# A change to a kernel

A Trainium2 kernel in Tile. Each change is traced through the code before it is run; then its result is given, and at the end why.

## The inputs

From the reference program:

~~~python
D_MODEL = 1024
BATCH = 1
SEQ = 512
DEPTH = 1
GRID_W = 64
CTX_LEN = 256
N_MIX_GROUPS = 4
D_GROUP = D_MODEL // N_MIX_GROUPS
D_MIX = N_MIX_GROUPS * D_GROUP
A_HEADS = 4
A_QK = 32
A_V = D_GROUP // A_HEADS
Q_BLOCK = 128
ROPE_BASE = 10000.0
B_HEADS = 4
B_DIM = D_GROUP // B_HEADS
WIN_R = 8
WIN_C = 16
POOL_SIZES = (2, 4, 8, 16)
POOL_CH = D_GROUP // len(POOL_SIZES)
HY_CH = D_GROUP
HY_ORDER = 2
HY_SHORT = 3
HY_BANDS = 16
HY_EMB = 1 + 2 * HY_BANDS
HY_HIDDEN = 64
HY_SIN_FREQ = 1.0
HY_MIN_DECAY = math.log(1e-2) / 1.5
HY_MAX_DECAY = math.log(1e-2) / 0.3
D_IN = 2 * A_HEADS * 2 * A_QK + A_HEADS * A_V + 3 * B_HEADS * B_DIM + D_GROUP + (HY_ORDER + 1) * HY_CH
N_EXPERTS = 16
N_EXPERT_GROUPS = 4
TOPK_GROUPS = 1
TOP_K = 2
D_EXPERT = 512
EPS = 1e-6
kernel_name = 'hybrid_diffusion_parallel_heads_moe'
F32 = jnp.float32
_drawn_inputs = setup_inputs
def setup_inputs(seed: int = 0) -> dict:
    key = jax.random.key(seed)
    ks = iter(jax.random.split(key, 40))
    def nrm(shape, s):
        return s * jax.random.normal(next(ks), shape, F32)
    return {
        'x': nrm((BATCH, SEQ, D_MODEL), 1.0),
        'c': nrm((BATCH, D_MODEL), 1.0),
        'ctx': nrm((BATCH, CTX_LEN, D_MODEL), 1.0),
        'c_ctx': nrm((D_MODEL,), 1.0),
        'norm1_g': 1.0 + nrm((DEPTH, D_MODEL), 0.1),
        'norm2_g': 1.0 + nrm((DEPTH, D_MODEL), 0.1),
        'ada_w': nrm((DEPTH, D_MODEL, 6 * D_MODEL), 0.5 * D_MODEL ** -0.5),
        'ada_b': nrm((DEPTH, 6 * D_MODEL), 0.02),
        'w_in': nrm((DEPTH, D_MODEL, D_IN), D_MODEL ** -0.5),
        'w_out': nrm((DEPTH, D_MIX, D_MODEL), D_MIX ** -0.5),
        'a_lambda': nrm((DEPTH, 4, A_QK), 0.1),
        'a_subln_g': 1.0 + nrm((DEPTH, A_V), 0.1),
        'b_rpb': nrm((DEPTH, B_HEADS, 2 * WIN_R - 1, 2 * WIN_C - 1), 0.1),
        'pool_w': nrm((DEPTH, len(POOL_SIZES), POOL_CH, POOL_CH), POOL_CH ** -0.5),
        'pool_scale': 1.0 + nrm((DEPTH, D_GROUP), 0.1),
        'hy_short_w': nrm((DEPTH, HY_SHORT, (HY_ORDER + 1) * HY_CH), 0.5),
        'hy_short_b': nrm((DEPTH, (HY_ORDER + 1) * HY_CH), 0.02),
        'hy_f_w1': nrm((DEPTH, HY_EMB, HY_HIDDEN), HY_EMB ** -0.5),
        'hy_f_b1': nrm((DEPTH, HY_HIDDEN), 0.1),
        'hy_f_w2': nrm((DEPTH, HY_HIDDEN, HY_HIDDEN), HY_HIDDEN ** -0.5),
        'hy_f_b2': nrm((DEPTH, HY_HIDDEN), 0.1),
        'hy_f_w3': nrm((DEPTH, HY_HIDDEN, HY_ORDER * 2 * HY_CH), HY_HIDDEN ** -0.5),
        'hy_f_b3': nrm((DEPTH, HY_ORDER * 2 * HY_CH), 0.1),
        'hy_skip': nrm((DEPTH, HY_ORDER, HY_CH), 0.5),
        'router_w': nrm((D_MODEL, N_EXPERTS), D_MODEL ** -0.5),
        'router_b': nrm((N_EXPERTS,), 0.01),
        'moe_w1': nrm((DEPTH, N_EXPERTS, D_MODEL, D_EXPERT), D_MODEL ** -0.5),
        'moe_w3': nrm((DEPTH, N_EXPERTS, D_MODEL, D_EXPERT), D_MODEL ** -0.5),
        'moe_w2': nrm((DEPTH, N_EXPERTS, D_EXPERT, D_MODEL), D_EXPERT ** -0.5),
        'final_g': 1.0 + nrm((D_MODEL,), 0.1),
    }
def setup_inputs(seed=0):
    import zlib
    import numpy as np
    out = dict(_drawn_inputs(seed))
    spreads = {}
    factors = {'a_lambda': 8.0, 'b_rpb': 32.416, 'a_subln_g': 3.203, 'pool_scale': 3.227}
    for name, (base, spread) in spreads.items():
        noise = np.random.default_rng([zlib.crc32(name.encode()), seed]).standard_normal(out[name].shape)
        drawn = base * np.exp(spread * noise) if base else spread * noise
        out[name] = jnp.asarray(drawn.astype(out[name].dtype))
    for name, factor in factors.items():
        out[name] = (out[name] * factor).astype(out[name].dtype)
    return out
~~~

## The kernel

This version passes the check below. Parts that the changes do not touch are left out, as marked.

~~~python
import math
from contextlib import ExitStack
import concourse.bass as bass
import concourse.tile as tile
from concourse import mybir
from concourse._compat import with_exitstack
F32 = mybir.dt.float32
F32R = mybir.dt.float32r
I32 = mybir.dt.int32
AF = mybir.ActivationFunctionType
ALU = mybir.AluOpType
AX = mybir.AxisListType
PSUM = bass.MemoryType.PSUM
DRAM = bass.MemoryType.DRAM
S = 512
CTX = 256
D = 1024
NE = 16
EPS = 1e-6
NX = 2
NXMAX = 7
NT = NE + NXMAX
BIG = 1.0e30
TWO_PI_INV = 1.0 / (2.0 * math.pi)
MAGIC = 12582912.0
PI_A = 6.28125
PI_B = 0.0019350051879882812
PI_C = 3.0199159819567e-07
PI_MAX = 3.1415925
C_ID, C_ROT, C_BONE, C_ONES, C_LT = 0, 128, 256, 384, 512
C_IOTA = 640
C_TOK = 768
C_E16 = 772
C_G4 = 788
C_TILE = 792
NC_A = 816
W_WIN = (0, 8, 24, 32)
@with_exitstack
def tile_hybrid_block(ctx, tc, ins, out, dbg=None):
    nc = tc.nc
    V, A, G, T, SY = nc.vector, nc.scalar, nc.gpsimd, nc.tensor, nc.sync
    cst = ctx.enter_context(tc.tile_pool(name="cst", bufs=1))
    blk = ctx.enter_context(tc.tile_pool(name="blk", bufs=1))
    dr = ctx.enter_context(tc.tile_pool(name="dr", bufs=1, space=DRAM))
    NRAW = 4
    def work(shape, dt, name, bufs=2):
        n = 4 * math.prod(shape[1:])
        for size, tag, cnt in ((128, "w0", 16), (2048, "w2", 10), (4096, "w4", 12), (8192, "b8", 12)):
            if n <= size:
                return blk.tile(shape, dt, tag=tag, name=name, bufs=cnt)
    b8 = work
    def f(ap):
        return ap.bitcast(F32)
    def split(hi, lo, src):
        A.copy(hi, src)
        V.tensor_sub(lo, src, f(hi))
    def mm3(ps, a, b, start, stop):
        T.matmul(ps, a[0], b[0], start=start, stop=False)
        T.matmul(ps, a[0], b[1], start=False, stop=False)
        T.matmul(ps, a[1], b[0], start=False, stop=stop)
    ca = cst.tile([128, NC_A], F32, name="ca")
    SY.dma_start(ca, ins["ca"])
    ident = ca[:, C_ID:C_ID + 128]
    rotp = ca[:, C_ROT:C_ROT + 128]
    bone = ca[:, C_BONE:C_BONE + 128]
    ones = ca[:, C_ONES:C_ONES + 128]
    ltri = ca[:, C_LT:C_LT + 128]
    iota = ca[:, C_IOTA:C_IOTA + 128]
    tokid = ca[:, C_TOK:C_TOK + 4]
    e16 = ca[:, C_E16:C_E16 + 16]
    g4 = ca[:, C_G4:C_G4 + 4]
    tcol = ca[:, C_TILE:C_TILE + NT]
    vec = cst.tile([128, ins["vec"].shape[1]], F32, name="vec")
    SY.dma_start(vec, ins["vec"])
    n1g, adab, shw, shb, psc, sub_g = (vec[:, 0:8], vec[:, 8:24], vec[:, 24:42], vec[:, 42:48],
                                       vec[:, 48:50], vec[:, 50:51])
    lamv = vec[:, 51:179]
    rbias = vec[:, 179:195]
    cvec = cst.tile([128, 8, 2], F32, name="cvec")
    SY.dma_start(cvec, ins["cc"])
    rw = cst.tile([128, 8, 16], F32, name="rw")
    SY.dma_start(rw, ins["rw"])
    epsb = cst.tile([128, 1], F32, name="epsb")
    V.memset(epsb, EPS)
    w1s = cst.tile([33, 64], F32, name="w1s")
    G.dma_start(w1s, ins["hw1"])
    w2s = cst.tile([64, 66], F32, name="w2s")
    G.dma_start(w2s, ins["hw2"])
    xd, cd = ins["x"], ins["ctx"]
    yd = dr.tile([NT * 128, 1024], F32, name="yd")
    z0 = work([128, 1024], F32, "z0")
    V.memset(z0, 0.0)
    for i in range(NE + NX, NT):
        G.dma_start(yd[i * 128:(i + 1) * 128, :], z0)
    raw_q = []
    def chunk(src, name):
        t = blk.tile([128, 2048], F32, tag="raw", name=name, bufs=NRAW)
        SY.dma_start(t, src)
        return t
    p1 = ExitStack()
    ps = p1.enter_context(tc.tile_pool(name="ps", bufs=8, space=PSUM))
    def bank(name, shape=(128, 512)):
        return ps.tile(list(shape), F32, tag="b", name=name)
    zt = work([33, 512], F32, "zt", 1)
    G.dma_start(zt, ins["zt"])
    w3s = work([65, 1024], F32, "w3s", 1)
    G.dma_start(w3s, ins["hw3"])
    dec = b8([128, 4, 256], F32, "dec")
    G.dma_start(dec, ins["dec"])
    def sine(dst, p, bias):
        u = work([64, 512], F32, "su", 1)
        k = work([64, 512], F32, "sk", 1)
        V.tensor_scalar(u, p, bias, None, op0=ALU.add)
        V.tensor_scalar(k, u, TWO_PI_INV, MAGIC, op0=ALU.mult, op1=ALU.add)
        V.tensor_scalar(k, k, MAGIC, None, op0=ALU.subtract)
        V.scalar_tensor_tensor(u, k, -PI_A, u, op0=ALU.mult, op1=ALU.add)
        V.scalar_tensor_tensor(u, k, -PI_B, u, op0=ALU.mult, op1=ALU.add)
        V.scalar_tensor_tensor(u, k, -PI_C, u, op0=ALU.mult, op1=ALU.add)
        V.tensor_scalar(u, u, PI_MAX, -PI_MAX, op0=ALU.min, op1=ALU.max)
        A.activation(dst, u, AF.Sin)
    h1 = work([64, 512], F32, "h1", 1)
    h2 = work([65, 512], F32, "h2", 1)
    V.memset(h2[64:65, :], 1.0)
    p = bank("f1", (64, 512))
    T.matmul(p, w1s, zt, start=True, stop=True)
    sine(h1, p, w2s[:, 64:65])
    p = bank("f2", (64, 512))
    T.matmul(p, w2s[:, 0:64], h1, start=True, stop=True)
    sine(h2[0:64, :], p, w2s[:, 65:66])
    hh = [b8([128, 2, 2, 2, 256], F32, f"hh{i}") for i in range(2)]
    ss = bank("ss")
    for j in range(4):
        sq = work([128, 2, 2, 256], F32, "sq", 1)
        for n in range(2):
            p = bank("f3")
            T.matmul(p, h2[:, j * 128:(j + 1) * 128], w3s[:, n * 512:(n + 1) * 512], start=True, stop=True)
            V.tensor_tensor(hh[j // 2][:, j % 2, n], p.rearrange("p (a c) -> p a c", a=2),
                            dec[:, j, None, :].to_broadcast([128, 2, 256]), op=ALU.mult)
        A.activation(sq, hh[j // 2][:, j % 2], AF.Square)
        for dd in range(2):
            T.matmul(ss, ones, sq[:, :, dd, :], start=(j == 0 and dd == 0), stop=(j == 3 and dd == 1))
    V.memset(hh[0][0:1, 0, :, 1, :], 0.0)
    rn = work([128, 2, 256], F32, "rn", 1)
    A.activation(rn, ss.rearrange("p (n c) -> p n c", n=2), AF.Sqrt, bias=epsb)
    V.reciprocal(rn, rn)
    V.tensor_scalar_mul(rn, rn, 1.0 / 512.0)
    skp = work([128, 2, 256], F32, "skp", 1)
    G.dma_start(skp, ins["skip"].partition_broadcast(128))
    V.tensor_scalar_mul(skp, skp, 1.0 / 512.0)
    hsp = {}
    for nm in ("s", "d"):
        hsp[nm] = [b8([128, 4, 2, 256], F32R, f"h{nm}{q}") for q in ("h", "l")]
    for j in range(4):
        for nm, op in (("s", ALU.add), ("d", ALU.subtract)):
            t = work([128, 2, 256], F32, "hsd")
            V.tensor_tensor(t, hh[j // 2][:, j % 2, :, 0, :], hh[j // 2][:, j % 2, :, 1, :], op=op)
            split(hsp[nm][0][:, j], hsp[nm][1][:, j], t)
    def load_fwd(ft):
        t = [work([128, 2, 4, 128], F32R, f"fwd{q}") for q in range(2)]
        for q in range(2):
            G.dma_start(t[q], ins["dftf"][:, ft, q])
        return t
    def load_inv(par):
        t = [work([128, 2, 2, 256], F32R, f"inv{q}") for q in range(2)]
        for q in range(2):
            G.dma_start(t[q], ins["dfti"][:, par, q])
        return t
    kd_ = dr.tile([2, 2, 128, 4, 256], F32, name="kspec")
    for ft in range(2):
        fw = load_fwd(ft)
        pk = []
        for m in range(4):
            p = bank("fk")
            for st in range(2):
                j = (m % 2) * 2 + st
                src = hsp["s" if m < 2 else "d"]
                mm3(p, [w[:, st, m, :] for w in fw], [w[:, j] for w in src], st == 0, st == 1)
            t = work([128, 2, 256], F32, f"fk{m}", 1)
            V.tensor_tensor(t, p.rearrange("p (n c) -> p n c", n=2), rn, op=ALU.mult)
            if m == 0:
                V.tensor_add(t, t, skp)
            pk.append(t)
        for n in range(2):
# ... lines 184 to 187 left out
            G.tensor_sub(k[:, 3, :], pk[3][:, n], pk[2][:, n])
            SY.dma_start(kd_[n, ft], k)
    sl = cst.tile([128, 8, 2], F32, name="sl")
    A.activation(sl, cvec, AF.Silu)
# ... lines 192 to 199 left out
    md = cst.tile([128, 16, 2], F32, name="md")
    V.tensor_tensor(md, pm.rearrange("p (a b) -> p a b", b=2), adab[:, :, None].to_broadcast([128, 16, 2]), op=ALU.add)
    m1 = cst.tile([128, 8, 2], F32, name="m1")
    V.tensor_scalar_add(m1, md[:, 8:16, :], 1.0)
    V.tensor_tensor(m1, m1, n1g[:, :, None].to_broadcast([128, 8, 2]), op=ALU.mult)
    def rstd_of(dst, ssq, n):
        A.activation(dst, ssq, AF.Sqrt, scale=1.0 / n, bias=epsb)
        V.reciprocal(dst, dst)
# ... lines 208 to 231 left out
    def wchunk(name, g):
        t = chunk(ins[name][g], name)
        hi = work([128, 2048], F32R, "wh")
        lo = work([128, 2048], F32R, "wl")
        split(hi, lo, t)
        return hi, lo
    def proj_T(g, with_ctx, use):
        w = [t.rearrange("p (k n) -> p k n", k=8) for t in wchunk("w_in", g)]
# ... lines 240 to 251 left out
    def proj_N(g, use):
        w = [t.rearrange("p (k n) -> p k n", k=8) for t in wchunk("w_in", g)]
        for j in range(6):
            p = bank("pn", (128, 256))
            for k in range(8):
                a = ([hT[q][k // 4][:, k % 4, j * 128:(j + 1) * 128] for q in range(2)] if j < 4 else
                     [hC[q][:, k, (j - 4) * 128:(j - 3) * 128] for q in range(2)])
                mm3(p, a, [t[:, k, :] for t in w], k == 0, k == 7)
            use(j, p)
    mix = [b8([128, 2, 2, 512], F32R, f"mix{g}") for g in range(0)]
    mixs = {}
    def mixt(kt_):
        if kt_ // 2 not in mixs:
            mixs[kt_ // 2] = b8([128, 2, 2, 512], F32R, f"mix{kt_ // 2}")
        return [mixs[kt_ // 2][:, q, kt_ % 2, :] for q in range(2)]
    x1T = work([128, 4, 256], F32, "x1T")
    x2c = work([128, 2, 512], F32, "x2c")
    vt = b8([128, 2, 4, 256], F32R, "vt")
    def short_conv(u, g, m, pl):
        hb = work([128, 512], F32, "hb")
        A.copy(hb.rearrange("p (r c) -> p c r", r=8), pl.rearrange("p (c r) -> p c r", r=8))
        ct = g * 2 + m
        A.activation(u, hb, AF.Identity, scale=shw[:, 6 + ct:7 + ct], bias=shb[:, ct:ct + 1])
        V.scalar_tensor_tensor(u[:, 1:512], hb[:, 0:511], shw[:, ct:ct + 1], u[:, 1:512], op0=ALU.mult, op1=ALU.add)
        V.scalar_tensor_tensor(u[:, 0:511], hb[:, 1:512], shw[:, 12 + ct:13 + ct], u[:, 0:511], op0=ALU.mult,
                               op1=ALU.add)
    def tr_time(u):
        p = bank("ut")
        uu = u.rearrange("p (s q) -> p s q", q=2)
        for j in range(4):
            T.transpose(p[:, j * 128:(j + 1) * 128], uu[:, (j % 2) * 128:(j % 2) * 128 + 128, j // 2], ident)
        return p.rearrange("p (j c) -> p j c", j=4)
    def use_v(m, pl, pc):
        u = work([128, 512], F32, "hu")
        short_conv(u, 2, m, pl)
        p = tr_time(u)
        split(vt[:, 0, :, m * 128:(m + 1) * 128], vt[:, 1, :, m * 128:(m + 1) * 128], p)
    def use_x1(m, pl, pc):
        u = work([128, 512], F32, "hu")
        short_conv(u, 0, m, pl)
        p = tr_time(u)
        A.copy(x1T[:, :, m * 128:(m + 1) * 128], p)
    def use_x2(m, pl, pc):
        short_conv(x2c[:, m, :], 1, m, pl)
# ... lines 296 to 298 left out
    def spectra(n, src):
        ys = []
        for ft in range(2):
            fwd = load_fwd(ft)
            K = work([128, 4, 256], F32, "kt")
            SY.dma_start(K, kd_[n, ft])
            pe, po = bank("pe"), bank("po")
            for par, pp in ((0, pe), (1, po)):
# ... lines 307 to 337 left out
            ys.append(y)
        return ys
    ys = spectra(0, vt)
    zt2 = b8([128, 2, 4, 256], F32R, "zt2")
# ... lines 342 to 376 left out
    def use_pool(m, pl, pc):
        PAD = 8
# ... lines 379 to 407 left out
    lr = cst.tile([128, 4], F32, name="lr")
# ... lines 409 to 415 left out
    qd = dr.tile([2, 256, 512], F32, name="qd")
    kd = dr.tile([2, 256, 768], F32, name="kd")
    def use_aqk(dst):
        def use(m, pl, pc):
# ... lines 420 to 429 left out
            n = 512
            if pc is not None:
                split(qs[:, 0, 512:], qs[:, 1, 512:], pc)
                n = 768
            for i in range(2):
                SY.dma_start(dst[i, m * 128:(m + 1) * 128, :], f(qs[:, i, :n]))
        return use
    proj_T(1, True, use_aqk(kd))
    proj_T(0, False, use_aqk(qd))
    avs = [b8([128, 6, 256], F32R, f"av{q}") for q in ("h", "l")]
    def use_av(j, p):
        split(avs[0][:, j, :], avs[1][:, j, :], p)
    proj_N(2, use_av)
    bqd = dr.tile([128, 2, 2, 512], F32, name="bqd")
    bkd = dr.tile([128, 2, 2, 768], F32, name="bkd")
    bvd = dr.tile([2, 768, 256], F32, name="bvd")
    def use_bk(m, pl, pc):
        t = work([128, 2, 768], F32R, "aqs", 1)
        split(t[:, 0, :512], t[:, 1, :512], pl)
        split(t[:, 0, 512:], t[:, 1, 512:], pc)
        SY.dma_start(bkd[:, :, m, :], f(t[:]))
    def use_bq(m, pl, pc):
        q = work([128, 512], F32, "aq")
        A.activation(q, pl, AF.Copy, scale=0.125)
        t = work([128, 2, 768], F32R, "aqs", 1)
        split(t[:, 0, :512], t[:, 1, :512], q)
        SY.dma_start(bqd[:, :, m, :], f(t[:, :, :512]))
    def use_bv(j, p):
        t = work([128, 2, 256], F32R, "bvs")
        split(t[:, 0], t[:, 1], p)
        SY.dma_start(bvd[:, j * 128:(j + 1) * 128, :].rearrange("q p c -> p q c"), f(t[:]))
    proj_T(4, True, use_bk)
    proj_T(3, False, use_bq)
    proj_N(5, use_bv)
    proj_T(6, False, use_pool)
    p1.close()
    p2 = ExitStack()
    ps3 = p2.enter_context(tc.tile_pool(name="ps3", bufs=1, space=PSUM))
    ps2 = p2.enter_context(tc.tile_pool(name="ps2", bufs=5, space=PSUM))
    def bank2(name, shape=(128, 512)):
        return ps2.tile(list(shape), F32, tag="b", name=name)
    sc = 32 ** -0.5
    for hp in range(2):
        os_ = work([128, 512], F32, "oA")
        for hh_ in range(2):
# ... lines 475 to 477 left out
            for cmp in range(2):
                r0 = h * 64 + cmp * 32
                for i, (qi, ki) in enumerate(((0, 0), (1, 0), (0, 1))):
                    SY.dma_start(f(qs[i * 32:(i + 1) * 32, cmp, :]), qd[qi, r0:r0 + 32, :])
                    SY.dma_start(f(ks[i * 32:(i + 1) * 32, cmp, :]), kd[ki, r0:r0 + 32, :])
            po = bank2("poA")
            for qp in range(2):
                aT = [work([128, 6, 256], F32R, f"aT{q}", 1) for q in range(2)]
                for qq in range(2):
                    qt = qp * 2 + qq
                    s3 = ps3.tile([128, 1536], F32, tag="s3", name="s3")
# ... lines 489 to 529 left out
        mh, ml = mixt(hp)
        split(mh, ml, os_)
    bq = b8([128, 2, 2, 512], F32R, "bq")
    SY.dma_start(f(bq[:]), bqd)
    bk = [b8([128, 2, 768], F32R, f"bk{q}") for q in range(2)]
    bv = [b8([128, 6, 256], F32R, f"bv{q}") for q in range(2)]
    bvx = b8([128, 2, 3, 256], F32R, "bvx")
    for q in range(2):
        SY.dma_start(f(bk[q][:]), bkd[:, q])
        SY.dma_start(f(bv[q][:]), bvd[q].rearrange("(j p) c -> p j c", p=128))
        SY.dma_start(f(bvx[:, q]), bvd[q, 64:448, :].rearrange("(j p) c -> p j c", p=128))
    for hp in range(2):
        os_ = work([128, 512], F32, "oA")
        for hh_ in range(2):
            h = hp * 2 + hh_
            rr = slice(hh_ * 64, hh_ * 64 + 64)
            bias = b8([128, 4, 256], F32, "bias")
            SY.dma_start(bias, ins["bias"][h])
            eT = [b8([128, 4, 512], F32R, f"eT{q}") for q in range(2)]
            po = bank2("poB")
            for qt in range(4):
                p = bank2("sB")
                w0 = W_WIN[qt] * 8
                for (o0, k0) in ((0, w0), (256, 512)):
                    mm3(p[:, o0:o0 + 256], [bq[rr, q, hp, qt * 128:(qt + 1) * 128] for q in range(2)],
                        [bk[q][rr, hp, k0:k0 + 256] for q in range(2)], True, True)
                e = work([128, 512], F32, "eB")
                mx = work([128, 1], F32, "mxB")
                V.tensor_add(e[:, :256], p[:, :256], bias[:, qt, :])
                A.copy(e[:, 256:], p[:, 256:])
                V.tensor_reduce(mx, e, axis=AX.X, op=ALU.max)
                V.tensor_scalar_mul(mx, mx, -1.0)
                l = work([128, 1], F32, "lB")
                A.activation(e, e, AF.Exp, bias=mx, accum_out=l)
                V.reciprocal(l, l)
                V.tensor_scalar_mul(e, e, l)
                p = bank2("tB")
                for i in range(4):
                    T.transpose(p[:, i * 128:(i + 1) * 128], e[:, i * 128:(i + 1) * 128], ident)
                pv = p.rearrange("p (c q) -> p c q", q=128)
                sl_ = slice(qt * 128, qt * 128 + 128)
                split(eT[0][:, :, sl_], eT[1][:, :, sl_], pv)
            cs_ = slice(hp * 128, hp * 128 + 128)
            for i in range(2):
                T.matmul(po, bv[0][:, 4 + i, cs_], eT[0][:, 2 + i, :], start=(i == 0), stop=False)
                T.matmul(po, bv[0][:, 4 + i, cs_], eT[1][:, 2 + i, :], start=False, stop=False)
                T.matmul(po, bv[1][:, 4 + i, cs_], eT[0][:, 2 + i, :], start=False, stop=False)
            for qt in range(4):
                sl_ = slice(qt * 128, qt * 128 + 128)
                for i in range(2):
                    if qt in (0, 3):
                        vv_ = [bv[q][:, (0 if qt == 0 else 2) + i, cs_] for q in range(2)]
                    else:
                        vv_ = [bvx[:, q, qt - 1 + i, cs_] for q in range(2)]
                    mm3(po[:, sl_], vv_, [eT[q][:, i, sl_] for q in range(2)], False, qt == 3 and i == 1)
            A.copy(os_[rr, :], po[rr, :])
        mh, ml = mixt(2 + hp)
        split(mh, ml, os_)
    rowd = dr.tile([4, 1024], F32, name="rowd")
    for i in range(2):
        acc = b8([128, 2048], F32, "acc")
        for k in range(8):
            t = chunk(ins["ada2"][i, k], "ad2")
            if k == 0:
                V.tensor_scalar_mul(acc, t, sl[:, k, 0:1])
            else:
                V.scalar_tensor_tensor(acc, t, sl[:, k, 0:1], acc, op0=ALU.mult, op1=ALU.add)
        ab = b8([1, 2048], F32, "ab")
        SY.dma_start(ab, ins["adab2"][i:i + 1, :])
        V.tensor_add(acc[0:1, :], acc[0:1, :], ab)
        row = b8([1, 4, 512], F32, "row")
        for q in range(4):
            p = bank2("mr", (1, 512))
            T.matmul(p, ones[:, 0:1], acc[:, q * 512:(q + 1) * 512], start=True, stop=True)
            A.copy(row[:, q, :], p)
        SY.dma_start(rowd[2 * i:2 * i + 2, :], row)
    def brow(i, name):
        t = work([128, 1024], F32, name)
        SY.dma_start(t, rowd[i].partition_broadcast(128))
        return t
    g1b = brow(0, "g1b")
    xl = [b8([128, 2, 1024], F32, f"xl{i}") for i in range(2)]
    for i in range(2):
        SY.dma_start(xl[i], xd[i * 256:(i + 1) * 256, :].rearrange("(j p) d -> p j d", p=128))
    hld = dr.tile([512, 1024], F32, name="hld")
    for half in range(2):
        w = [wchunk("w_out", half * 2 + i) for i in range(2)]
        for j in range(4):
            p = bank2("pw")
            for k in range(8):
                wv = [w[k // 4][q].rearrange("p (k n) -> p k n", k=4)[:, k % 4, :] for q in range(2)]
                mm3(p, [mixt(k)[q][:, j * 128:(j + 1) * 128] for q in range(2)], wv, k == 0, k == 7)
            t = work([128, 512], F32, "mo")
            V.tensor_mul(t, p, g1b[:, half * 512:(half + 1) * 512])
            xv = xl[j // 2][:, j % 2, half * 512:(half + 1) * 512]
            V.tensor_add(xv, xv, t)
    lg = cst.tile([128, 4, 16], F32, name="lg")
    sh2b, sc2b = brow(1, "sh2b"), brow(2, "sc2b")
    n2b = work([128, 1024], F32, "n2b", 1)
    SY.dma_start(n2b, ins["n2g"].partition_broadcast(128))
    V.scalar_tensor_tensor(sc2b, sc2b, 1.0, n2b, op0=ALU.add, op1=ALU.mult)
    for j in range(4):
        xv = xl[j // 2][:, j % 2, :]
        s1 = work([128, 1024], F32, "xsq", 1)
        r = work([128, 1], F32, "xr", 4)
        A.activation(s1, xv, AF.Square, accum_out=r)
        rstd_of(r, r, 1024.0)
        hl = work([128, 1024], F32, "xin", 4)
        V.scalar_tensor_tensor(hl, xv, r, sc2b, op0=ALU.mult, op1=ALU.mult)
        V.tensor_add(hl, hl, sh2b)
        SY.dma_start(hld[j * 128:(j + 1) * 128, :], hl)
        plg = bank2("plg", (128, 16))
        for g in range(2):
            p = bank2("tH")
            for i in range(4):
                k = g * 4 + i
                T.transpose(p[:, i * 128:(i + 1) * 128], hl[:, k * 128:(k + 1) * 128], ident)
            ht = work([128, 4, 128], F32, "htr")
            A.copy(ht, p.rearrange("p (c q) -> p c q", q=128))
            for i in range(4):
                k = g * 4 + i
                T.matmul(plg, ht[:, i, :], rw[:, k, :], start=(k == 0), stop=(k == 7))
        A.copy(lg[:, j, :], plg)
    def small(shape, name, dt=F32):
        return cst.tile(shape, dt, name=name)
    mx = small([128, 4, 1], "r_mx")
    V.tensor_reduce(mx, lg, axis=AX.X, op=ALU.max)
    sco = small([128, 4, 16], "r_sc")
    V.tensor_tensor(sco, lg, mx.to_broadcast([128, 4, 16]), op=ALU.subtract)
    A.activation(sco, sco, AF.Exp)
    V.tensor_reduce(mx, sco, axis=AX.X, op=ALU.add)
    V.reciprocal(mx, mx)
    V.tensor_tensor(sco, sco, mx.to_broadcast([128, 4, 16]), op=ALU.mult)
    sel = small([128, 4, 16], "r_sel")
    V.tensor_tensor(sel, sco, rbias[:, None, :].to_broadcast([128, 4, 16]), op=ALU.add)
    s5 = sel.rearrange("p j (g a b) -> p (j g) a b", a=2, b=2)
    hi2 = small([128, 16, 2], "r_hi")
    lo2 = small([128, 16, 2], "r_lo")
    V.tensor_tensor(hi2, s5[:, :, :, 0], s5[:, :, :, 1], op=ALU.max)
    V.tensor_tensor(lo2, s5[:, :, :, 0], s5[:, :, :, 1], op=ALU.min)
    t1 = small([128, 16], "r_t1")
    t2 = small([128, 16], "r_t2")
    gs = small([128, 4, 4], "r_gs")
    gsf = gs.rearrange("p j g -> p (j g)")
    V.tensor_tensor(t1, hi2[:, :, 0], hi2[:, :, 1], op=ALU.min)
    V.tensor_tensor(t2, lo2[:, :, 0], lo2[:, :, 1], op=ALU.max)
    V.tensor_tensor(t1, t1, t2, op=ALU.max)
    V.tensor_tensor(t2, hi2[:, :, 0], hi2[:, :, 1], op=ALU.max)
    V.tensor_tensor(gsf, t1, t2, op=ALU.add)
    def first_max(dst, src, w, wt, n):
        m = small([128, 4, 1], "fm_m" + dst.tensor.name)
        V.tensor_reduce(m, src, axis=AX.X, op=ALU.max)
        V.tensor_tensor(dst, src, m.to_broadcast([128, 4, n]), op=ALU.is_equal)
        V.tensor_tensor(dst, dst, wt[:, None, :].to_broadcast([128, 4, n]), op=ALU.mult)
        V.tensor_reduce(m, dst, axis=AX.X, op=ALU.max)
        V.tensor_tensor(dst, dst, m.to_broadcast([128, 4, n]), op=ALU.is_equal)
    gm = small([128, 4, 4], "r_gm")
    first_max(gm, gs, None, g4, 4)
    sm = small([128, 4, 16], "r_sm")
    gmb = small([128, 4, 4], "r_gmb")
    V.tensor_scalar(gmb, gm, BIG, BIG, op0=ALU.mult, op1=ALU.subtract)
    s4 = lambda t: t.rearrange("p j (g a) -> p (j g) a", a=4)
    V.tensor_tensor(s4(sm), s4(sel), gm.rearrange("p j (g o) -> p (j g) o", o=1).to_broadcast([128, 16, 4]), op=ALU.mult)
    V.tensor_tensor(s4(sm), s4(sm), gmb.rearrange("p j (g o) -> p (j g) o", o=1).to_broadcast([128, 16, 4]), op=ALU.add)
    oh = [small([128, 4, 16], f"r_oh{k}") for k in range(2)]
    first_max(oh[0], sm, None, e16, 16)
    V.scalar_tensor_tensor(sm.rearrange("p j e -> p (j e)"), oh[0].rearrange("p j e -> p (j e)"), -2.0 * BIG,
                           sm.rearrange("p j e -> p (j e)"), op0=ALU.mult, op1=ALU.add)
    first_max(oh[1], sm, None, e16, 16)
    gate = small([128, 4, 2], "r_gate")
    tt = small([128, 4, 16], "r_tt")
    for k in range(2):
        V.tensor_mul(tt, oh[k], sco)
        V.tensor_reduce(gate[:, :, k:k + 1], tt, axis=AX.X, op=ALU.add)
    gsum = small([128, 4, 1], "r_gsum")
    V.tensor_tensor(gsum, gate[:, :, 0:1], gate[:, :, 1:2], op=ALU.add)
    V.reciprocal(gsum, gsum)
    V.tensor_tensor(gate, gate, gsum.to_broadcast([128, 4, 2]), op=ALU.mult)
    M = small([128, 4, 16], "r_M")
    V.tensor_add(M, oh[0], oh[1])
    pc_ = bank2("pcnt", (128, 128))
    T.matmul(pc_[:, 0:64], ltri, M.rearrange("p j e -> p (j e)"), start=True, stop=True)
    T.matmul(pc_[:, 64:128], ones, M.rearrange("p j e -> p (j e)"), start=True, stop=True)
    cn = small([128, 2, 4, 16], "r_cn")
    V.tensor_copy(cn, pc_.rearrange("p (a j e) -> p a j e", a=2, j=4))
    pos, tot = cn[:, 0], cn[:, 1]
    for j in range(1, 4):
        V.tensor_add(pos[:, j, :], pos[:, j, :], tot[:, j - 1, :])
        V.tensor_add(tot[:, j, :], tot[:, j, :], tot[:, j - 1, :])
    cnt = tot[:, 3, :]
    nx = small([128, 16], "r_nx")
    V.tensor_scalar(nx, cnt, 128.5, None, op0=ALU.is_gt)
    for th in (256.5, 384.5):
        V.scalar_tensor_tensor(nx, cnt, th, nx, op0=ALU.is_gt, op1=ALU.add)
    xi = small([128, 16], "r_xi")
    zz = small([128, 16], "r_zz")
    V.memset(zz, 0.0)
    V.tensor_tensor_scan(xi, nx, zz, 0.0, op0=ALU.add, op1=ALU.add)
    xb = small([128, 16], "r_xb")
    V.tensor_sub(xb, xi, nx)
    eb = small([128, 16], "r_eb")
    V.tensor_scalar(eb, e16, -128.0, 16.0 * 128.0, op0=ALU.mult, op1=ALU.add)
    off = small([128, 16], "r_off")
    V.tensor_scalar(off, xb, 128.0, 128.0 * (NE - 1), op0=ALU.mult, op1=ALU.add)
    V.tensor_sub(off, off, eb)
    slot = small([128, 4, 16], "r_slot")
    V.tensor_scalar(slot, pos, 127.5, None, op0=ALU.is_gt)
    V.tensor_tensor(slot, slot, off[:, None, :].to_broadcast([128, 4, 16]), op=ALU.mult)
    V.tensor_add(slot, slot, pos)
    V.tensor_tensor(slot, slot, eb[:, None, :].to_broadcast([128, 4, 16]), op=ALU.add)
    sk = small([128, 4, 2], "r_sk")
    for k in range(2):
        V.tensor_mul(tt, oh[k], slot)
        V.tensor_reduce(sk[:, :, k:k + 1], tt, axis=AX.X, op=ALU.add)
    ski = small([128, 4, 2], "r_ski", I32)
    V.tensor_copy(ski, sk)
    s128 = small([128, 4, 2], "r_s128")
    sti = small([128, 4, 2], "r_sti", I32)
    srow = small([128, 4, 2], "r_srow")
    V.tensor_scalar(sti, ski, 7, None, op0=ALU.arith_shift_right)
    V.tensor_copy(s128, sti)
    V.scalar_tensor_tensor(srow, s128, -128.0, sk, op0=ALU.mult, op1=ALU.add)
    pid = bank2("pid", (128, NT))
    first = True
    for j in range(4):
        for k in range(2):
            ohp = work([128, 128], F32, "ohp")
            V.tensor_scalar(ohp, iota, srow[:, j, k:k + 1], None, op0=ALU.is_equal)
            oht = work([128, NT], F32, "oht")
            V.tensor_scalar(oht, tcol, s128[:, j, k:k + 1], tokid[:, j:j + 1], op0=ALU.is_equal, op1=ALU.mult)
            T.matmul(pid, ohp, oht, start=first, stop=(j == 3 and k == 1))
            first = False
    ids = small([128, NT], "r_ids", I32)
    V.tensor_copy(ids, pid)
    xe = small([128, NXMAX], "r_xe")
    xc = small([128, 16], "r_xc")
    for i in range(NXMAX):
        V.tensor_scalar(xc, xi, float(i) + 0.5, None, op0=ALU.is_lt)
        V.tensor_reduce(xe[:, i:i + 1], xc, axis=AX.X, op=ALU.add)
    V.tensor_scalar_min(xe, xe, 15.0)
    wi = small([128, NXMAX, 6], "r_wi")
    for i in range(6):
        V.tensor_scalar(wi[:, :, i], xe, 768.0, 128.0 * i, op0=ALU.mult, op1=ALU.add)
    V.tensor_tensor(wi, wi, tokid[:, 0:1, None].to_broadcast([128, NXMAX, 6]), op=ALU.add)
    wix = small([128, NXMAX, 6], "r_wix", I32)
    V.tensor_copy(wix, wi)
    nxi = small([128, 1], "r_nxi", I32)
    V.tensor_copy(nxi, xi[:, 15:16])
    p2.close()
    p3 = ExitStack()
    ps4 = p3.enter_context(tc.tile_pool(name="ps4", bufs=1, space=PSUM))
    mw = ins["moe_w"]
    mwr = mw.rearrange("e c p n -> (e c p) n")
    def expert_tile(tix, e, xix):
        xg = work([128, 1024], F32, "xin", 4)
        G.indirect_dma_start(out=xg, out_offset=None, in_=hld[:, :],
                             in_offset=bass.IndirectOffsetOnAxis(ap=ids[:, tix:tix + 1], axis=0))
        xT = [b8([128, 8, 128], F32R, f"xT{q}") for q in range(2)]
        for g in range(2):
            p = ps4.tile([128, 4, 128], F32, tag="tp", name="tpx", bufs=2)
            for i in range(4):
                k = g * 4 + i
                T.transpose(p[:, i, :], xg[:, k * 128:(k + 1) * 128], ident)
            split(xT[0][:, g * 4:g * 4 + 4, :], xT[1][:, g * 4:g * 4 + 4, :], p)
        w = []
        for c in range(6):
            if e is not None:
                t = chunk(mw[e, c], "mw")
            else:
                t = blk.tile([128, 2048], F32, tag="raw", name="mwx", bufs=NRAW)
                G.indirect_dma_start(out=t, out_offset=None, in_=mwr,
                                     in_offset=bass.IndirectOffsetOnAxis(ap=wix[:, xix, c:c + 1], axis=0))
            hi = work([128, 2048], F32R, "wh")
            lo = work([128, 2048], F32R, "wl")
            split(hi, lo, t)
            if c == 0:
                ph = [ps4.tile([128, 512], F32, tag=f"h{q}", name=f"h{q}", bufs=2) for q in range(2)]
            if c < 4:
                wv = [t_.rearrange("p (k n) -> p k n", k=4) for t_ in (hi, lo)]
                for i in range(4):
                    k = (c // 2) * 4 + i
                    mm3(ph[c % 2], [x[:, k, :] for x in xT], [v[:, i, :] for v in wv], k == 0, k == 7)
            if c == 3:
                hs = work([128, 512], F32, "mo")
                A.activation(hs, ph[0], AF.Silu)
                V.tensor_mul(hs, hs, ph[1])
                p = ps4.tile([128, 4, 128], F32, tag="tp", name="tph", bufs=2)
                for i in range(4):
                    T.transpose(p[:, i, :], hs[:, i * 128:(i + 1) * 128], ident)
                hx = [work([128, 4, 128], F32R, f"hx{q}") for q in range(2)]
                split(hx[0], hx[1], p)
                py = [ps4.tile([128, 512], F32, tag=f"y{q}", name=f"y{q}", bufs=1) for q in range(2)]
            if c >= 4:
                wv = [t_.rearrange("p (k n) -> p k n", k=2) for t_ in (hi, lo)]
                for i in range(2):
                    fk = (c - 4) * 2 + i
                    for n in range(2):
                        mm3(py[n], [x[:, fk, :] for x in hx], [v[:, i, n * 512:(n + 1) * 512] for v in wv],
                            fk == 0, fk == 3)
        ysb = work([128, 1024], F32, "ysb")
        for n in range(2):
            A.copy(ysb[:, n * 512:(n + 1) * 512], py[n])
        SY.dma_start(yd[tix * 128:(tix + 1) * 128, :], ysb)
    for e in range(NE):
        expert_tile(e, e, None)
        if e == 7:
            for i in range(NX):
                expert_tile(NE + i, None, i)
    nxv = nc.values_load(nxi[0:1, 0:1], min_val=0, max_val=NXMAX)
    if 1 == 0:
        for i in range(NX, NXMAX):
            expert_tile(NE + i, None, i)
    g2b = brow(3, "g2b")
    fg = work([128, 1024], F32, "n2b", 1)
    SY.dma_start(fg, ins["fg"].partition_broadcast(128))
    for j in range(4):
        yk = []
        for k in range(2):
            y = work([128, 1024], F32, "xin", 4)
            G.indirect_dma_start(out=y, out_offset=None, in_=yd[:, :],
                                 in_offset=bass.IndirectOffsetOnAxis(ap=ski[:, j, k:k + 1], axis=0))
            yk.append(y)
        V.tensor_scalar_mul(yk[0], yk[0], gate[:, j, 0:1])
        V.scalar_tensor_tensor(yk[0], yk[1], gate[:, j, 1:2], yk[0], op0=ALU.mult, op1=ALU.add)
        V.tensor_mul(yk[0], yk[0], g2b)
        xv = xl[j // 2][:, j % 2, :]
        V.tensor_add(yk[0], yk[0], xv)
        s1 = work([128, 1024], F32, "xsq", 1)
        r = work([128, 1], F32, "xr", 4)
        A.activation(s1, yk[0], AF.Square, accum_out=r)
        rstd_of(r, r, 1024.0)
        V.scalar_tensor_tensor(yk[0], yk[0], r, fg, op0=ALU.mult, op1=ALU.mult)
        SY.dma_start(out[j * 128:(j + 1) * 128, :], yk[0])
    p3.close()
def _consts():
    import numpy as np
    f32 = np.float32
    c = {}
    pos = np.arange(S)
    t_of = (pos % 8) * 64 + pos // 8
    ca = np.zeros((128, NC_A), f32)
    i = np.arange(128)
    ca[:, C_ID:C_ID + 128] = np.eye(128)
    for m in range(128):
        if m % 32 < 16:
            ca[m + 16, C_ROT + m] = -1.0
        else:
            ca[m - 16, C_ROT + m] = 1.0
    ca[:, C_BONE:C_BONE + 128] = (i[:, None] // 64 == i[None, :] // 64) / 64.0
    ca[:, C_ONES:C_ONES + 128] = 1.0
    ca[:, C_LT:C_LT + 128] = i[:, None] < i[None, :]
    ca[:, C_IOTA:C_IOTA + 128] = i[None, :]
    ca[:, C_TOK:C_TOK + 4] = i[:, None] + 128 * np.arange(4)[None, :]
    ca[:, C_E16:C_E16 + 16] = 16 - np.arange(16)
    ca[:, C_G4:C_G4 + 4] = 4 - np.arange(4)
    ca[:, C_TILE:C_TILE + NT] = np.arange(NT)
    c["ca"] = ca
    inv = f32(10000.0) ** (-np.arange(8, dtype=f32) / f32(8))
    row = (t_of // 64).astype(f32)
    col = (t_of % 64).astype(f32)
    ang = np.concatenate([row[:, None] * inv, col[:, None] * inv], axis=-1).astype(f32)
    cs = np.stack([np.cos(ang), np.sin(ang)], 0).astype(f32)
    c["rope"] = np.ascontiguousarray(cs[:, :, i % 16].transpose(2, 0, 1))
    t = np.arange(S, dtype=f32)
    par = np.concatenate([np.arange(0, S, 2), np.arange(1, S, 2)])
    tn = (t / f32(S - 1)).astype(f32)
    bands = np.linspace(1e-4, 15, 16, dtype=f32)
    ang = (f32(2.0 * math.pi / S) * t[:, None] * bands[None, :]).astype(f32)
    z = np.concatenate([tn[:, None], np.cos(ang), np.sin(ang)], axis=-1).astype(f32)
    c["zt"] = np.ascontiguousarray(z[par].T)
    lo, hi = math.log(1e-2) / 1.5, math.log(1e-2) / 0.3
    deltas = np.abs(np.linspace(lo, hi, 256, dtype=f32))
    dec = np.exp(-tn[:, None] * deltas).astype(f32)
    c["dec"] = np.ascontiguousarray(dec[par].reshape(4, 128, 256).transpose(1, 0, 2))
    s = np.arange(256, dtype=np.float64)
    fr = np.arange(256) + 0.5
    we = 2 * np.pi * (2 * s)[:, None] * fr[None, :] / 1024
    wo = 2 * np.pi * (2 * s + 1)[:, None] * fr[None, :] / 1024
    mats = [np.cos(we), np.cos(wo), np.sin(we), np.sin(wo), np.cos(we).T, np.sin(we).T]
    mats = np.stack(mats, 0).astype(f32)
    u = mats.view(np.uint32)
    h = ((u + 0x7FF + ((u >> 12) & 1)) & np.uint32(0xFFFFF000)).view(f32)
    hl = np.stack([h, mats - h], 0)
    hl = hl.reshape(2, 6, 2, 128, 256)
    c["dftf"] = np.ascontiguousarray(hl[:, :4].reshape(2, 4, 2, 128, 2, 128).transpose(3, 4, 0, 2, 1, 5))
    hi_ = np.stack([hl[:, [4, 5]], hl[:, [1, 3]]], 0)
    c["dfti"] = np.ascontiguousarray(hi_.transpose(4, 0, 1, 3, 2, 5))
    cnt = []
    ti = np.arange(S)
    for w in (2, 4, 8, 16):
        cnt.append(np.clip(ti + w // 2, 0, S) - np.clip(ti - w // 2, 0, S))
    ic = (f32(1.0) / np.stack(cnt, 0).astype(f32)).astype(f32)
    c["icnt"] = np.ascontiguousarray(ic.repeat(64, axis=0).reshape(2, 128, S).transpose(1, 0, 2))
    return c
def _layout(inp):
    import numpy as np
    f32 = np.float32
    g = {k: np.asarray(v, dtype=f32) for k, v in inp.items()}
    d = _consts()
    pos = np.arange(S)
    t_of = (pos % 8) * 64 + pos // 8
    d["x"] = g["x"][0][t_of]
    d["ctx"] = g["ctx"][0]
    vec = np.zeros((128, 195), f32)
    colf = lambda a: a.reshape(-1, 128).T
    vec[:, 0:8] = colf(g["norm1_g"][0])
    vec[:, 8:24] = colf(g["ada_b"][0, :2048])
    vec[:, 24:42] = colf(g["hy_short_w"][0].reshape(-1))
    vec[:, 42:48] = colf(g["hy_short_b"][0])
    vec[:, 48:50] = colf(g["pool_scale"][0])
    vec[:, 50] = np.tile(g["a_subln_g"][0], 2)
# ... lines 941 to 976 left out
    d["bias"] = bias
    w1 = g["moe_w1"][0].reshape(NE, 2, 4, 128, 512)
    w3 = g["moe_w3"][0].reshape(NE, 2, 4, 128, 512)
    w13 = np.stack([w1, w3], 2).transpose(0, 1, 2, 4, 3, 5).reshape(NE, 4, 128, 2048)
    w2 = g["moe_w2"][0].reshape(NE, 2, 2, 128, 1024).transpose(0, 1, 3, 2, 4).reshape(NE, 2, 128, 2048)
    d["moe_w"] = np.concatenate([w13, w2], 1)
    return {k: np.ascontiguousarray(v) for k, v in d.items()}
def kernel(**inputs):
    import numpy as _np
    import concourse.bacc as _bacc
    import concourse.tile as _tile
    from concourse import mybir as _mybir
    from concourse.bass_utils import run_bass_kernel_spmd as _run
    nc = _bacc.Bacc("TRN2", target_bir_lowering=False, num_devices=1)
    data = _layout(inputs)
    arrays, aps = {}, {}
    for name, a in data.items():
        arrays[f"in_{name}_dram"] = a
        aps[name] = nc.dram_tensor(f"in_{name}_dram", a.shape, _mybir.dt.from_np(a.dtype), kind="ExternalInput").ap()
    o = nc.dram_tensor("out_0_dram", (S, D), _mybir.dt.from_np(_np.dtype("float32")), kind="ExternalOutput").ap()
    with _tile.TileContext(nc) as tc:
        tile_hybrid_block(tc, aps, o)
    r = _run(nc, [arrays], core_ids=[0])
    got = _np.asarray(r.results[0]["out_0_dram"])
    return _np.ascontiguousarray(got.reshape(64, 8, D).transpose(1, 0, 2)).reshape(1, S, D)
~~~

## The check

Each version is built for the chip and then run in the instruction-level simulator with its race detector on. The run must end, and the outputs must be finite and agree with the reference within bounds. A version can fail by a data race, a semaphore race, a deadlock, NaN or inf, wrong values, a read of memory that it has not written, or a refusal by the build. The simulator fills memory that was never written with NaN and refuses most reads of bytes that still belong to an earlier tile. Tile gives a tile its slot at its first write; tiles of one tag take their slots in the order in which the code first writes them, while other ready work may be reordered; a deadlock over slots is found when the kernel is built. The race detector takes semaphore waits and drains, with what follows from them, as order. Queue order serves between TensorE's matmuls and transposes, except in the row-tile case below; on another engine it does not order a compute instruction's write after an earlier compute instruction's read, whatever the distance. It also counts as data races, when nothing orders them, two engines on one PSUM bank and 32-partition quadrant, reads included; two matmuls from different row tiles of one tiling mode into one bank and quadrant; and two Pool instructions in which different Q7 cores both read or both write the same 16 partitions, the cores being counted from each operand's start partition. A wait on an engine's compute instruction covers its earlier compute instructions. Most reads of SBUF or PSUM bytes last written under another tensor's name are refused, padding included.

## Change 1, to the kernel above

~~~diff
--- before.py
+++ after.py
@@ -40,11 +40,15 @@
     nc = tc.nc
     V, A, G, T, SY = nc.vector, nc.scalar, nc.gpsimd, nc.tensor, nc.sync
     cst = ctx.enter_context(tc.tile_pool(name="cst", bufs=1))
-    blk = ctx.enter_context(tc.tile_pool(name="blk", bufs=1))
+    pb = ExitStack()
+    blk = pb.enter_context(tc.tile_pool(name="blk", bufs=1))
     dr = ctx.enter_context(tc.tile_pool(name="dr", bufs=1, space=DRAM))
     NRAW = 4
+    pool = [blk]
     def work(shape, dt, name, bufs=2):
         n = 4 * math.prod(shape[1:])
+        if pool[0] is not blk:
+            return pool[0].tile(shape, dt, tag=name, name=name, bufs=bufs)
         for size, tag, cnt in ((128, "w0", 16), (2048, "w2", 10), (4096, "w4", 12), (8192, "b8", 12)):
             if n <= size:
                 return blk.tile(shape, dt, tag=tag, name=name, bufs=cnt)
@@ -93,8 +97,10 @@
     for i in range(NE + NX, NT):
         G.dma_start(yd[i * 128:(i + 1) * 128, :], z0)
     raw_q = []
+    def rawt(name):
+        return pool[0].tile([128, 2048], F32, tag="raw", name=name, bufs=NRAW)
     def chunk(src, name):
-        t = blk.tile([128, 2048], F32, tag="raw", name=name, bufs=NRAW)
+        t = rawt(name)
         SY.dma_start(t, src)
         return t
     p1 = ExitStack()
@@ -611,6 +617,7 @@
     xl = [b8([128, 2, 1024], F32, f"xl{i}") for i in range(2)]
     for i in range(2):
         SY.dma_start(xl[i], xd[i * 256:(i + 1) * 256, :].rearrange("(j p) d -> p j d", p=128))
+    xld = dr.tile([512, 1024], F32, name="xld")
     hld = dr.tile([512, 1024], F32, name="hld")
     for half in range(2):
         w = [wchunk("w_out", half * 2 + i) for i in range(2)]
@@ -634,6 +641,7 @@
         r = work([128, 1], F32, "xr", 4)
         A.activation(s1, xv, AF.Square, accum_out=r)
         rstd_of(r, r, 1024.0)
+        SY.dma_start(xld[j * 128:(j + 1) * 128, :], xv)
         hl = work([128, 1024], F32, "xin", 4)
         V.scalar_tensor_tensor(hl, xv, r, sc2b, op0=ALU.mult, op1=ALU.mult)
         V.tensor_add(hl, hl, sh2b)
@@ -796,7 +804,7 @@
             if e is not None:
                 t = chunk(mw[e, c], "mw")
             else:
-                t = blk.tile([128, 2048], F32, tag="raw", name="mwx", bufs=NRAW)
+                t = rawt("mwx")
                 G.indirect_dma_start(out=t, out_offset=None, in_=mwr,
                                      in_offset=bass.IndirectOffsetOnAxis(ap=wix[:, xix, c:c + 1], axis=0))
             hi = work([128, 2048], F32R, "wh")
@@ -836,9 +844,13 @@
             for i in range(NX):
                 expert_tile(NE + i, None, i)
     nxv = nc.values_load(nxi[0:1, 0:1], min_val=0, max_val=NXMAX)
-    if 1 == 0:
-        for i in range(NX, NXMAX):
-            expert_tile(NE + i, None, i)
+    pb.close()
+    with tc.If(nxv > NX):
+        with tc.tile_pool(name="over", bufs=1) as po_:
+            pool[0] = po_
+            for i in range(NX, NXMAX):
+                expert_tile(NE + i, None, i)
+    pool[0] = ctx.enter_context(tc.tile_pool(name="fin", bufs=1))
     g2b = brow(3, "g2b")
     fg = work([128, 1024], F32, "n2b", 1)
     SY.dma_start(fg, ins["fg"].partition_broadcast(128))
@@ -852,7 +864,8 @@
         V.tensor_scalar_mul(yk[0], yk[0], gate[:, j, 0:1])
         V.scalar_tensor_tensor(yk[0], yk[1], gate[:, j, 1:2], yk[0], op0=ALU.mult, op1=ALU.add)
         V.tensor_mul(yk[0], yk[0], g2b)
-        xv = xl[j // 2][:, j % 2, :]
+        xv = work([128, 1024], F32, "xv", 4)
+        SY.dma_start(xv, xld[j * 128:(j + 1) * 128, :])
         V.tensor_add(yk[0], yk[0], xv)
         s1 = work([128, 1024], F32, "xsq", 1)
         r = work([128, 1], F32, "xr", 4)
~~~

### Trace

1. The diff, hunk by hunk.
   - Hunk 1: `blk` moves from `ctx` to the new stack `pb`. A list `pool = [blk]` is added. `work` allocates by name as tag when `pool[0]` is no longer `blk`.
   - Hunk 2: `rawt` allocates the `raw` tiles from `pool[0]`; `chunk` calls it.
   - Hunk 3: new DRAM tile `xld` [512, 1024].
   - Hunk 4: each row block of `xv` is stored to `xld`.
   - Hunk 5: the indirect weight load takes its tile from `rawt("mwx")`.
   - Hunk 6: the dead `if 1 == 0` becomes `pb.close()`, `tc.If(nxv > NX)` with pool `over` inside, then pool `fin` in `ctx`.
   - Hunk 7: the final residual comes from `xld` through a new tile `xv` with 4 buffers.

2. Hunks 1 and 2 while `pool[0] is blk`: does any tag change? The test is false, so the size table applies: `w0`/16, `w2`/10, `w4`/12, `b8`/12, as before. `rawt` gives tag `raw`, 4 buffers, from `blk`. Up to `pb.close()` the allocations match the old ones in order and size. `b8 = work` binds the same function, so `b8` follows the switch later. No printed line rebinds `pool`; `use_pool` is another name. Closed by the table lines themselves.

3. Hunk 3/4: does `xld` receive final data? The `w_out` loop adds both halves: half 0 writes `xv` columns 0:512 for j = 0..3, half 1 writes 512:1024. `SY.dma_start(xld[j * 128:(j + 1) * 128, :], xv)` follows in the j loop, where `xv = xl[j // 2][:, j % 2, :]` is [128, 1024]. j = 0 stores rows 0..127 from `xl[0][:,0]`, j = 2 rows 256..383 from `xl[1][:,0]`, j = 3 rows 384..511. All 512 rows are written. The DMA's read follows V's write through a tracked tile dependency. Nothing writes `xv` afterwards: `hl` and `s1` are separate tiles. Source is SBUF, destination DRAM, both F32, so HWDGE needs no cast. The row order is the one used for `out`, so block j matches. Closed.

4. Slots of `b8` and the new lifetime. `xl` previously held two of the 12 `b8` slots to the end; its last readers are now the `xld` stores and the `hl` computations. It is released earlier, with no new allocation in `blk`. In the expert phase `wh` and `wl` cycle through `b8`; two more free slots cannot add a wait. `xT` of 4096 bytes sits in `w4`, unchanged. No deadlock arises there.

5. Who still uses a `blk` tile after `pb.close()`? The body of `expert_tile` reads `ids`, `wix`, `ident` (all `cst`), `hld` and `mwr` (DRAM). The tail reads `ski`, `gate` (`small`, hence `cst`), `epsb`, `rowd`, `yd`, `xld`. The old tail read of `xl` is gone. `yk`, `s1`, `r`, `fg`, `g2b` are fresh from `fin`. No tile of the closed pool is named. Closed by `xv = work([128, 1024], F32, "xv", 4)`.

6. Space of `over`, per partition. `xin` 4×4096 = 16 KiB; `xT0`, `xT1` 2×4096 each = 16; `raw` 4×8192 = 32; `wh`, `wl` 2×8192 each = 32; `mo` 2×2048 = 4; `hx0`, `hx1` 2×2048 each = 8; `ysb` 2×4096 = 8. The total is 116 KiB. The closed `blk` had 20 + 48 + 96 + 32 = 196 KiB plus `w0`, so `over` fits inside that range. `fin`: `g2b` 8, `n2b` 4, `xin` 16, `xv` 16, `xsq` 4, and `xr` small: about 48 KiB. Both fit.

7. Slots inside `over`: can a tag jam? For i = 2, c = 0..5 uses `raw` 0,1,2,3,0,1. Each raw tile is read by its own `split` directly after, so slot 0 is free by c = 4. `wh`/`wl` alternate 2 slots, each consumed by matmuls of its own c. `xT` lives from the start to c = 3, two slots per name. `hx` lives c = 3 to 5, one of two. A middle trip, i = 4, reuses slots of i = 2. Last trip i = 6 gives tix = 22, `ids[:, 22:23]` with NT = 23, and `wix[:, 6, ...]` with NXMAX = 7, both in bounds. `yd` rows 2816..2943 lie within 23·128 = 2944. No jam and no overflow.

8. PSUM in the block: `ps4` stays open. `tp` 2, `h0` 2, `h1` 2, `y0` 1, `y1` 1 make 8 banks, as before. The outside tiles of those tags have finishing readers outside (`A.copy(ysb..., py[n])`, the `split`s), and no later reader in the tail needs PSUM. The release of these outside tiles does not depend on the inside. `mm3` groups start with k == 0 in their own bank. Closed.

9. Is the condition well formed, and which path runs? `xi[:, 15:16]` is the count of extra tiles, cast to `nxi` and loaded by `nc.values_load`, already executed before the change. If extras exceeded 2, slots at or past tile 18 would read the zeros from `z0`, giving tokens without expert output; the passing version shows the checked data do not plainly need them. The body is then skipped, or if run it computes valid rows. The zeros at tiles 18..22 were written long before through `yd`, so either path leaves every row written.

10. Does the If order `blk`'s readers against `fin`'s writers when skipped? `fin` reuses addresses of `blk`: `g2b` and `fg` are DMA-written where `wh` or `ysb` may have been. `SY.dma_start(yd..., ysb)` of the last expert may still be reading. Tile generates all semaphores and schedules the block as a discrete unit, so the release of the closed pool must be waited for outside the block too. A wait placed only inside would race on the skipped path; no printed line places one by hand. This rests on Tile's dependency tracking, which is stated to remove sync burden. The suspicion finds no failing line.

11. Pool nesting: `blk` closes while `dr` (DRAM) and `ps4` (PSUM) are open. In SBUF the open pools are `cst` then `blk`, so `blk` is the top. `over` opens and closes inside the If; `fin` then opens above `cst`. `p3.close()` precedes `fin`'s exit, but their memories differ. Per memory the order is nested.

12. Hunk 7 tail: the `xv` load reads `xld` after its stores. The Trainium skill's DMA page says the same queue does not order two DMAs and only the completion semaphore does; the tracked DRAM tile dependency supplies that wait. j = 0..3 use 4 slots, one each. `xin` uses 2 per j over 4 slots: j = 2 waits for slots of earlier j, whose last readers do not depend on j = 2. `V.tensor_add(yk[0], yk[0], xv)` has two SBUF inputs from partition 0 and equal shapes. `fg` lives in `n2b` with one buffer and is allocated once. Values equal the old residual bit for bit.

13. Weighing. Values, bounds, space and slots all close. The riskiest new access is the first write of `fin` tiles over bytes of `blk` when the If is skipped. It is covered by the release at `pb.close()`, placed before and outside the `with tc.If` line, together with Tile's own semaphores. The remaining doubt is the builder's handling of pools around an If. The forecast is a pass.

Verdict before the run: it passes the check (chance of passing: 77 in 100).

### Result

The version passed the check.

## Why change 1 passed

A near version deadlocked:

~~~text
DeadlockException: Deadlock detected!
Tile wh_6772 (needed by I-6747, BassTileConditionalBlock from kernel.py::839) is waiting for a slot of tag 'b8' of pool 'blk' (bufs=12); only 2 of that tag's slots are held (by xl0_3470, xl1_3471), but this control-flow block can't start until as many are free as its body uses.
If the tiles on a line above must be live at the same time, raise bufs= for their tag or give some of them another tag.
  line 997, in kernel: with _tile.TileContext(nc) as tc:
~~~

From that version to this one (the hunks that bear on the fault; 2 others are left out):

~~~diff
--- before.py
+++ after.py
@@ -41,9 +41,13 @@
     V, A, G, T, SY = nc.vector, nc.scalar, nc.gpsimd, nc.tensor, nc.sync
     cst = ctx.enter_context(tc.tile_pool(name="cst", bufs=1))
-    blk = ctx.enter_context(tc.tile_pool(name="blk", bufs=1))
+    pb = ExitStack()
+    blk = pb.enter_context(tc.tile_pool(name="blk", bufs=1))
     dr = ctx.enter_context(tc.tile_pool(name="dr", bufs=1, space=DRAM))
     NRAW = 4
+    pool = [blk]
     def work(shape, dt, name, bufs=2):
         n = 4 * math.prod(shape[1:])
+        if pool[0] is not blk:
+            return pool[0].tile(shape, dt, tag=name, name=name, bufs=bufs)
         for size, tag, cnt in ((128, "w0", 16), (2048, "w2", 10), (4096, "w4", 12), (8192, "b8", 12)):
             if n <= size:
@@ -612,4 +618,5 @@
     for i in range(2):
         SY.dma_start(xl[i], xd[i * 256:(i + 1) * 256, :].rearrange("(j p) d -> p j d", p=128))
+    xld = dr.tile([512, 1024], F32, name="xld")
     hld = dr.tile([512, 1024], F32, name="hld")
     for half in range(2):
@@ -635,4 +642,5 @@
         A.activation(s1, xv, AF.Square, accum_out=r)
         rstd_of(r, r, 1024.0)
+        SY.dma_start(xld[j * 128:(j + 1) * 128, :], xv)
         hl = work([128, 1024], F32, "xin", 4)
         V.scalar_tensor_tensor(hl, xv, r, sc2b, op0=ALU.mult, op1=ALU.mult)
@@ -837,7 +845,11 @@
                 expert_tile(NE + i, None, i)
     nxv = nc.values_load(nxi[0:1, 0:1], min_val=0, max_val=NXMAX)
+    pb.close()
     with tc.If(nxv > NX):
-        for i in range(NX, NX + 1):
-            expert_tile(NE + i, None, i)
+        with tc.tile_pool(name="over", bufs=1) as po_:
+            pool[0] = po_
+            for i in range(NX, NXMAX):
+                expert_tile(NE + i, None, i)
+    pool[0] = ctx.enter_context(tc.tile_pool(name="fin", bufs=1))
     g2b = brow(3, "g2b")
     fg = work([128, 1024], F32, "n2b", 1)
@@ -853,5 +865,6 @@
         V.scalar_tensor_tensor(yk[0], yk[1], gate[:, j, 1:2], yk[0], op0=ALU.mult, op1=ALU.add)
         V.tensor_mul(yk[0], yk[0], g2b)
-        xv = xl[j // 2][:, j % 2, :]
+        xv = work([128, 1024], F32, "xv", 4)
+        SY.dma_start(xv, xld[j * 128:(j + 1) * 128, :])
         V.tensor_add(yk[0], yk[0], xv)
         s1 = work([128, 1024], F32, "xsq", 1)
~~~

The place most likely to break is the slot demand of the conditional block. The near version's message states the rule: the block "can't start until as many are free as its body uses".

There `work` still drew from `blk`. Its single trip, `range(NX, NX + 1)`, made six `wh` and six `wl` tiles of 8192 bytes, 12 tiles of tag `b8` with 12 buffers. `xl0` and `xl1` held two, because the tail read `xv = xl[j // 2][:, j % 2, :]` after the block. At most 10 could be free, so the wait was endless.

Here `pool[0] = po_` together with `if pool[0] is not blk:` sends the body's tiles to `over`, a new pool that no outside tile holds. `pb.close()` gives back `blk`, whose large tags take 196 KiB per partition, before `over` (116 KiB) opens. That close is sound only because `xl` has no later reader: `SY.dma_start(xld[j * 128:(j + 1) * 128, :], xv)` saves all 512 rows after the last write of `xl`, and the tail loads them back into a `fin` tile.

The body still uses all 8 `ps4` banks. Their earlier tiles are all read out before the block, and the tail needs none.

On a chip. No chip run of this version is shown, and a pass in the simulator leaves that open.

The trace in hindsight. Steps 5, 7 and 8 decided it: no `blk` tile is read after the close, `over` has its own slots, and the PSUM slots are freed outside. None states the rule of the message, by which the near version's block could start only when all 12 `b8` slots its body used were free; step 7 looked only for jams trip by trip.

Step 7 is false in part: "i = 4, reuses slots of i = 2" fails for `xin`, whose 4 buffers make i = 6 the first reuse.

Step 10 rested on trust in Tile's tracking for `fin` over old `blk` bytes. The pass settles that for the path the simulator took; the printed result does not say whether the body ran, so the other path is not run. The sums of 116, 196 and 48 KiB recount correctly.

To carry over. When tile code moves into a Tile `If`, count per tag all slots the body uses against those held by tiles still read after the block. If the pool is closed first, check that every such tile was saved elsewhere and is no longer read.
